# A change to a kernel

A Trainium2 kernel in raw Bass. Each change is traced through the code before it is run; then its result is given, and at the end why.

## The inputs

From the reference program:

~~~python
D_MODEL = 1024
BATCH = 1
SEQ = 512
DEPTH = 1
CHUNK = 64
EPS = 1e-6
NEG = -1e30
SWA_HEADS = 8
SWA_KV_HEADS = 2
SWA_HEAD_DIM = 64
SWA_WINDOW = 128
SWA_WINDOW_CHUNKS = SWA_WINDOW // CHUNK
MLA_HEADS = 8
MLA_Q_RANK = 256
MLA_KV_RANK = 128
MLA_NOPE_DIM = 64
MLA_ROPE_DIM = 32
MLA_V_DIM = 64
MLA_Q_BLOCK = 128
ROPE_THETA = 10000.0
SWA_Q_COLS = SWA_HEADS * SWA_HEAD_DIM
SWA_KV_COLS = SWA_KV_HEADS * SWA_HEAD_DIM
IN_COLS = SWA_Q_COLS + 2 * SWA_KV_COLS + MLA_Q_RANK + MLA_KV_RANK + MLA_ROPE_DIM
D_MIX = SWA_HEADS * SWA_HEAD_DIM + MLA_HEADS * MLA_V_DIM
PEER_HEADS = 8
PEER_N_KEYS = 128
PEER_N_EXPERTS = PEER_N_KEYS * PEER_N_KEYS
PEER_KEY_DIM = 128
PEER_TOPK = 16
PEER_TOKEN_BLOCK = 128
kernel_name = "hybrid_swa_mla_peer_adaln_block"
_drawn_inputs = setup_inputs
def setup_inputs(seed: int = 0) -> dict:
    key = jax.random.key(seed)
    ks = jax.random.split(key, 24)
    f32 = jnp.float32
    L = DEPTH
    def nrm(k, shape, scale):
        return jax.random.normal(k, shape, f32) * scale
    def gain(k, shape):
        return 1.0 + 0.05 * jax.random.normal(k, shape, f32)
    x = jax.random.normal(ks[0], (BATCH, SEQ, D_MODEL), f32)
    c = jax.random.normal(ks[1], (BATCH, D_MODEL), f32)
    positions = (jnp.arange(SEQ, dtype=jnp.int32)[None, :]
                 + jax.random.randint(ks[2], (BATCH, 1), 0, 1024, dtype=jnp.int32))
    return {
        'x': x,
        'c': c,
        'positions': positions,
        'w_ada': nrm(ks[3], (L, D_MODEL, 6 * D_MODEL), 0.5 * D_MODEL ** -0.5),
        'b_ada': nrm(ks[4], (L, 6 * D_MODEL), 0.02),
        'norm1_g': gain(ks[5], (L, D_MODEL)),
        'norm2_g': gain(ks[6], (L, D_MODEL)),
        'w_in': nrm(ks[7], (L, D_MODEL, IN_COLS), D_MODEL ** -0.5),
        'swa_q_norm': gain(ks[8], (L, SWA_HEAD_DIM)),
        'swa_k_norm': gain(ks[9], (L, SWA_HEAD_DIM)),
        'swa_sinks': nrm(ks[10], (L, SWA_HEADS), 1.0),
        'mla_q_a_norm': gain(ks[11], (L, MLA_Q_RANK)),
        'mla_kv_a_norm': gain(ks[12], (L, MLA_KV_RANK)),
        'mla_w_uq': nrm(ks[13], (L, MLA_Q_RANK, MLA_HEADS * (MLA_NOPE_DIM + MLA_ROPE_DIM)), MLA_Q_RANK ** -0.5),
        'mla_w_ukv': nrm(ks[14], (L, MLA_KV_RANK, MLA_HEADS * (MLA_NOPE_DIM + MLA_V_DIM)), MLA_KV_RANK ** -0.5),
        'mla_q_norm': gain(ks[15], (L, MLA_NOPE_DIM + MLA_ROPE_DIM)),
        'mla_k_norm': gain(ks[16], (L, MLA_NOPE_DIM + MLA_ROPE_DIM)),
        'w_out': nrm(ks[17], (L, D_MIX, D_MODEL), D_MIX ** -0.5),
        'peer_w_query': nrm(ks[18], (L, D_MODEL, PEER_HEADS * PEER_KEY_DIM), D_MODEL ** -0.5),
        'peer_sub_keys': nrm(ks[19], (L, PEER_HEADS, 2, PEER_N_KEYS, PEER_KEY_DIM // 2), (PEER_KEY_DIM // 2) ** -0.5),
        'peer_u': nrm(ks[20], (L, PEER_N_EXPERTS, D_MODEL), D_MODEL ** -0.5),
        'peer_v': nrm(ks[21], (L, PEER_N_EXPERTS, D_MODEL), PEER_HEADS ** -0.5),
    }
def setup_inputs(seed=0):
    import zlib
    import numpy as np
    out = dict(_drawn_inputs(seed))
    spreads = {}
    factors = {'norm1_g': 4.591,
     'swa_q_norm': 6.842,
     'swa_k_norm': 7.026,
     'mla_q_a_norm': 8.0,
     'mla_kv_a_norm': 4.289,
     'mla_q_norm': 8.0,
     'mla_k_norm': 8.0,
     'norm2_g': 5.47}
    for name, (base, spread) in spreads.items():
        noise = np.random.default_rng([zlib.crc32(name.encode()), seed]).standard_normal(out[name].shape)
        drawn = base * np.exp(spread * noise) if base else spread * noise
        out[name] = __import__('jax').numpy.asarray(drawn.astype(out[name].dtype))
    for name, factor in factors.items():
        out[name] = (out[name] * factor).astype(out[name].dtype)
    return out
~~~

## The kernel

This version passes the check below. Parts that the changes do not touch are left out, as marked.

~~~python
import concourse.bass as bass
from concourse import mybir
from concourse.alu_op_type import AluOpType as ALU
from contextlib import ExitStack
F32 = mybir.dt.float32
F32R = mybir.dt.float32r
I32 = mybir.dt.int32
U32 = mybir.dt.uint32
ACT = mybir.ActivationFunctionType
X = mybir.AxisListType.X
P = 128
D = 1024
T = 512
KD = D // P
TT = T // P
EPS = 1e-6
# ... lines 17 to 19 left out
MH, NOPE, ROPE, VD = 8, 64, 32, 64
QK = NOPE + ROPE
# ... lines 22 to 29 left out
PH, NK, KTOP, PD = 8, 128, 16, 64
NT = NK
HB = 4
CH = 512
# ... lines 34 to 37 left out
XR = P // XT
TD = ND * P - XT
SLOTS = PH * KTOP
SU = SLOTS + SLOTS // XR
S0, SEARCH, BUILD, GP, GB = 11, 17, P // (2 * HB), 16, 4
NROWS = 7
NC = KTOP // 2 * (KTOP + 1)
MASKED = 1e33
PW = 260
PI2_A, PI2_B, PI2_C = 6.28125, 0.0019350051879882812, 3.019916050e-07
ROUND = 12582912.0
# ... lines 49 to 55 stand in the diff
        def sem(name):
            return ctx.enter_context(nc.semaphore(name))
        BASE = 16512
        END = 229344
        def region(start, entries):
            out, at = [], start
            for name, shape, dt in entries:
                size = 4
                for s in shape[1:]:
                    size *= s
                out.append(nc.alloc_sbuf_tensor_at(name, shape, dt, offset=at))
# ... lines 67 to 77 stand in the diff
        (m_late,), _ = region(at0, [("m_late", [P, 2, 2 * MH, QK], F32)])
        (wlo0, whi0, wlo2), _ = region(at0, [("wlo0", [P, KD, CH], F32R), ("whi0", [P, KD, CH], F32R), ("wlo2", [P, KD, CH], F32R)])
        (oTlo,), _ = region(at1, [("oTlo", [P, KD, T], F32R)])
        (z, qkc, wuq, wukv, kvm, m2, distm, pb, qkT, g_swa, g_cq, g_ckv, g_mla, trig, posq,
         posqf, ss, rz, mss, mrz, nm, sm, rsm, sinks, freq, ropet), _ = region(at2, [
            ("z", [P, TT, IN_COLS], F32), ("qkc", [P, 2, 4, T], F32),
            ("wuq", [P, 2, MH * QK], F32), ("wukv", [P, MH * (NOPE + VD)], F32),
# ... lines 85 to 91 stand in the diff
            ("freq", [P, ROPE // 2], F32), ("ropet", [P, 3, 2 * MH, ROPE // 2], F32)])
        def heads(tt):
            return m2[:, tt, :, :] if tt < 2 else m_late[:, tt - 2, :, :]
# ... lines 95 to 111 left out
        (qpT,), _ = region(at1, [("qpT", [P, PH, T], F32)])
        (h2hi, h2lo), at3 = region(at2, [("h2hi", [P, KD, T], F32R), ("h2lo", [P, KD, T], F32R)])
        (y_more,), _ = region(at2, [("y_more", [P, D], F32)])
        (h2T,), at_h = region(at3, [("h2T", [P, KD, T], F32)])
        (skT, rstd2), at_h = region(at_h, [("skT", [P, PH, NK], F32), ("rstd2", [P, T], F32)])
# ... lines 117 to 123 stand in the diff
            ("sixf", [P, 2, PH, KTOP], F32), ("best", [P, PH, KTOP], F32), ("bi", [P, PH, KTOP], U32),
            ("bia", [P, 2, PH, KTOP], U32), ("qr", [P, 2, PH, KTOP], F32), ("IJW", [P, 3, PH, KTOP], F32),
            ("eW", [P, PH, KTOP], F32), ("eS", [P, PH], F32), ("eR", [P, PH], F32)])
        (eq,), at_q = region(at_t, [("eq", [P, 2, PH, KTOP, KTOP], F32)])
# ... lines 128 to 141 left out
        row_res, _ = region(BASE, [(f"row_res{b}", [P, D], F32) for b in range(4)])
# ... lines 143 to 153 left out
        ps = ctx.enter_context(nc.psum_tensor("ps", [P, 8, 512], F32))
        ada_ps = ps[:, 7, 0:6 * KD]
# ... lines 156 to 160 left out
        keys = nc.dram_tensor("keys", (TT, P, 2 * PH * NK), F32).ap()
        x_in = sem("x_in")
        c_in = sem("c_in")
        small_in = sem("small_in")
        up_in = sem("up_in")
        chunk_in = [sem(f"chunk_in{i}") for i in range(6)]
        chunk_used = [sem(f"chunk_used{i}") for i in range(6)]
        acc_done = sem("acc_done")
        const = sem("const")
# ... lines 170 to 178 stand in the diff
        z_sb = sem("z_sb")
        z_stat = sem("z_stat")
# ... lines 181 to 187 left out
        zq_sb = sem("zq_sb")
# ... lines 189 to 197 left out
        m_ready = sem("m_ready")
        mt_ps = sem("mt_ps")
        mt_sb = sem("mt_sb")
# ... lines 201 to 238 left out
        s_out = [sem(f"s_out{b}") for b in range(2)]
# ... lines 240 to 251 left out
        row_in = [sem(f"row_in{b}") for b in range(NROWS)]
# ... lines 253 to 271 left out
        dve_step = sem("dve_step")
# ... lines 273 to 275 left out
        chunks, slot, place, uses = [], [], {}, [0] * 6
        for kind, j, at in (("ada", 2, 0), ("ada", 3, 1), ("ada", 0, 3), ("ada", 1, 4), ("in", 1, 2), ("in", 2, 0), ("in", 0, 1),
                            ("ada", 4, 3), ("ada", 5, 4), ("ada", 8, 3), ("ada", 9, 4), ("out", 0, 2), ("out", 1, 0),
                            ("ada", 6, 5), ("ada", 7, 5), ("query", 0, 2), ("query", 1, 0), ("ada", 10, 5), ("ada", 11, 5)):
            place[kind, j] = len(chunks)
            chunks.append((kind, weights_of[kind], j, min(CH, weights_of[kind].shape[1] - j * CH)))
# ... lines 282 to 295 stand in the diff
        def heads_of(kind):
            return 2 if kind == "s" else 1
# ... lines 298 to 313 left out
        build_at = {p: S0 + (p - 1) * (SEARCH + BUILD) + SEARCH for p in range(1, TT)}
# ... lines 315 to 322 left out
        row_step = []
# ... lines 324 to 328 left out
        more_at = tail_at + 5 + (SU - SLOTS) // 3
        row_step = row_step[:SLOTS] + [tail_at + 2 + j // 3 for j in range(SU - SLOTS)] + \
# ... lines 331 to 349 left out
        def _(sp):
            def load_chunk(n):
                at, before = slot[n]
                if before:
                    sp.wait_ge(chunk_used[at], before)
                _, w, j, cols = chunks[n]
                sp.dma_start(chunk(n)[:, :, 0:cols],
                             w[:, j * CH:j * CH + cols].rearrange("(k p) n -> p k n", p=P)).then_inc(chunk_in[at], 16)
            sp.dma_start(cT[:], c).then_inc(c_in, 16)
            sp.dma_start(res[:], xT).then_inc(x_in, 16)
# ... lines 360 to 363 left out
            sp.wait_ge(mt_ps, 4 * TT)
            load_chunk(place["out", 1])
            sp.wait_ge(o_sb, NU)
            for n in range(place["ada", 6], place["ada", 10]):
                load_chunk(n)
            sp.wait_ge(mix_ps, KD)
            sp.dma_start(skT[:], sub_keys).then_inc(sk_in, 16)
            def load_tile(m):
                if 3 <= m < NT + 3:
                    sp.wait_ge(*low_done(m - 3))
                elif m >= NT + 3:
                    sp.wait_ge(v_lo, m - NT - 2)
                src = u_tiles[m] if m < NT else v_tiles[m - NT]
                sp.dma_start(raw[m % 3][:], src).then_inc(t_in[m % 3], 16)
# ... lines 378 to 380 left out
            load_chunk(place["ada", 11])
            load_tile(2)
            sp.wait_ge(x1_ready, KD)
# ... lines 384 to 390 stand in the diff
                sp.dma_start(gates[p - 1, :, part_, :], stage[:, part_, :]).then_inc(g_out, 16)
            def load_weights(n):
                if n >= 4:
                    sp.wait_ge(c_mul, n - 3)
                if n % GB == 0:
                    b = n // GB
                    sp.dma_start(gate[b % 2][:], gates[:, :, n:n + GB, :].rearrange("a p i t -> p a i t")).then_inc(gate_in[b % 2], 16)
                sp.wait_ge(a_out[n % 2], 16 * (n // 2 + 2))
                sp.dma_start(act_in[n % 4][:], gelus[n]).then_inc(act_back[n % 4], 16)
            for m in range(3, NT + 2):
                load_tile(m)
                for p in range(1, TT):
                    if m == search_at[p - 1] + 10:
                        sp.wait_ge(s_free, p)
                        sp.wait_ge(s_out[p % 2], 16 * ((p + 1) // 2))
                        sp.dma_start(s[:].rearrange("p a n -> p (a n)"), keys[p]).then_inc(s_in, 16)
# ... lines 407 to 409 left out
                if m == build_at[TT - 1] + 6:
                    sp.wait_ge(more_ready, 1)
                    sp.dma_start(more[0], Ef[P - XT:P, :]).then_inc(more_out, 16)
                    sp.dma_start(more[1], IJW[P - XT:P, 2, :, :].rearrange("p h k -> p (h k)")).then_inc(more_out, 16)
                if m == build_at[TT - 1] + 8:
                    sp.wait_ge(more_out, 32)
                    sp.dma_start(E2[:].bitcast(F32), more[0].rearrange("t (r k) -> (t r) k", r=XR)).then_inc(more_in, 16)
                    sp.dma_start(wg[:, SLOTS:SU], more[1].rearrange("t (r k) -> (t r) k", r=XR)).then_inc(more_in, 16)
                if m == tail_at + 4:
                    sp.wait_ge(oh_used, NGROUPS + 2)
                    sp.wait_ge(g_out, 16 * GP * (ND - 1))
# ... lines 421 to 427 left out
            sp.wait_ge(row_used, 2 * SU)
            sp.dma_start(res[:], x1).then_inc(x1_in, 16)
            for d in range(KD):
                sp.wait_ge(y_sb, d + 1)
                sp.dma_start(outT[d], res[:, d, :]).then_inc(out_done, 16)
# ... lines 433 to 439 stand in the diff
            nc.gpsimd.memset(ident[:], 0.0).then_inc(pool_step, 1)
            pool.wait_ge(pool_step, 1)
            nc.gpsimd.affine_select(out=ident[:], in_=ident[:], compare_op=ALU.not_equal, fill=1.0, base=0,
                                    pattern=[[-1, P]], channel_multiplier=1).then_inc(const, 1)
            def sum_squares(out, squares, ready, done, count):
                for k in range(1, count):
# ... lines 446 to 448 left out
                    nc.gpsimd.tensor_tensor(out, squares[:, 0, :] if k == 1 else out, squares[:, k, :], ALU.add).then_inc(done, 1)
            sum_squares(rstd1, hT, sq1, sq1_sum, KD)
            for tt in range(TT):
# ... lines 452 to 455 left out
                nc.gpsimd.tensor_copy(mk[:, :, NOPE:QK],
                                      z[:, tt, Z_KR:Z_KR + ROPE].unsqueeze(1).to_broadcast([P, MH, ROPE])).then_inc(m_built, 1)
# ... lines 458 to 461 left out
            def gather(g):
# ... lines 463 to 466 left out
                if g >= NROWS:
                    pool.wait_ge(row_used, g - NROWS + 1)
# ... lines 469 to 471 left out
                at = E[:, slot_:slot_ + 1] if slot_ < SLOTS else E2[:, slot_ - SLOTS:slot_ - SLOTS + 1]
                nc.gpsimd.indirect_dma_start(rows[g % NROWS], None, table,
                                             bass.IndirectOffsetOnAxis(ap=at, axis=0)).then_inc(row_in[g % NROWS], 16)
            g = 0
# ... lines 476 to 482 stand in the diff
                gather(g)
                g += 1
        @block.scalar
        def _(act):
            steps = [0]
            def settled(ins):
                steps[0] += 1
                ins.then_inc(act_step, 1)
                act.wait_ge(act_step, steps[0])
            act.sem_inc(gelu_done, 1)
            act.sem_inc(g_sb, 2)
            for b in range(2):
                act.sem_inc(a_out[b], 16)
            act.dma_start(b_cols[:], b_ada).then_inc(small_in, 16)
            act.dma_start(g1[:], norm1_g).then_inc(small_in, 16)
            act.dma_start(g2[:], norm2_g).then_inc(small_in, 16)
            act.dma_start(posq[:], position_cols).then_inc(small_in, 16)
            act.dma_start(g_swa[:, 0, :], swa_q_norm.partition_broadcast(P)).then_inc(small_in, 16)
# ... lines 501 to 516 stand in the diff
            act.dma_start(wuq[:], mla_w_uq.rearrange("(k p) n -> p k n", p=P)).then_inc(up_in, 16)
            act.dma_start(wukv[:], mla_w_ukv).then_inc(up_in, 16)
            def copy_z(n, tt):
                q = z_order.index(n) * TT + tt
                cols = chunks[place["in", n]][3]
# ... lines 522 to 526 left out
                nc.scalar.activation(dst, src, ACT.Copy).then_inc(z_sb, 1)
# ... lines 528 to 545 left out
            nc.scalar.activation(rz[:, :, SH:12], rz[:, :, SH:12], ACT.Sqrt).then_inc(z_sd, 1)
            copy_z(0, 0)
            square_queries(0)
            for tt in range(TT):
                act.wait_ge(zt_ps, tt + 1)
                nc.scalar.activation(kcT[:, :, tt * P:(tt + 1) * P], ps[:, tt, :].rearrange("p (g t) -> p g t", g=4),
                                     ACT.Copy).then_inc(zt_sb, 1)
            def copy_projections(tt):
# ... lines 554 to 556 left out
                nc.scalar.activation(mq[:, 512:768], ps[:, 1, 0:256], ACT.Copy).then_inc(up_sb, 1)
                act.wait_ge(up_ps, 2 * tt + 2)
                nc.scalar.activation(kvm[:, tt, :], ps[:, 2:4, :].rearrange("p a b -> p (a b)"), ACT.Copy).then_inc(up_sb, 1)
# ... lines 560 to 562 left out
            def root_heads(tt):
                act.wait_ge(m_var, tt + 1)
                nc.scalar.activation(mrz[:], mrz[:], ACT.Sqrt).then_inc(m_sd, 1)
            def copy_heads(tt):
# ... lines 567 to 573 stand in the diff
                                     ACT.Copy).then_inc(zq_sb, 1)
            def root_queries(tt):
                act.wait_ge(z_var, 2 + tt)
                nc.scalar.activation(rz[:, tt, 0:SH], rz[:, tt, 0:SH], ACT.Sqrt).then_inc(z_sd, 1)
# ... lines 578 to 588 left out
            root_heads(1)
            act.wait_ge(chunk_used[0], 2)
            copy_projections(2)
# ... lines 592 to 607 stand in the diff
            def exponentials(u):
                kind, b, _, _ = units[u]
                act.wait_ge(biased, u + 1)
# ... lines 611 to 621 left out
            def copy_pt(u):
                kind, b, _, _ = units[u]
# ... lines 624 to 627 left out
                nc.scalar.activation(pt[:, u % 2, slots_, :], ps[:, 4 + u % 2, :].rearrange("p (s q) -> p s q", q=P)[:, slots_, :],
                                     ACT.Copy).then_inc(pt_sb, 1)
            exponentials(0)
            whi, n = parts["out", 0][0], place["out", 0]
            for u in range(NU):
# ... lines 633 to 635 left out
                if u == 16:
                    act.wait_ge(chunk_in[slot[n][0]], 16 * (slot[n][1] + 1))
                    act.wait_ge(chunk_used[1], uses[1])
# ... lines 639 to 644 left out
                if 24 <= u < 24 + KD // 2:
                    nc.scalar.activation(oThi[:, u - 24, :], oT[:, u - 24, :], ACT.Copy).then_inc(o_hi, 1)
            def high_w(key):
                n = place[key]
                act.wait_ge(chunk_in[slot[n][0]], 16 * (slot[n][1] + 1))
                nc.scalar.activation(parts[key][0][:], chunk(n), ACT.Copy).then_inc(w_hi, 1)
            act.wait_ge(o_sb, NU)
# ... lines 652 to 657 stand in the diff
                if k == 4:
                    high_w(("query", 0))
            act.wait_ge(ms2, 1)
            nc.scalar.activation(rstd2[:], ps[:, 5, :], ACT.Sqrt, bias=eps[:], scale=1.0 / D).then_inc(sd2, 1)
            for k in range(KD):
                act.wait_ge(h2_scaled, k + 1)
                nc.scalar.activation(h2hi[:, k, :], h2T[:, k, :], ACT.Identity,
# ... lines 665 to 670 stand in the diff
            def high(m):
                act.wait_ge(t_in[m % 3], 16 * (m // 3 + 1))
# ... lines 673 to 676 left out
                nc.scalar.activation(hi[m % 3][:], raw[m % 3][:], ACT.Copy).then_inc(t_hi, 1)
            act.wait_ge(const, 3)
            act.wait_ge(chunk_used[5], uses[5])
# ... lines 680 to 688 stand in the diff
                last.then_inc(s_copied, 1)
                if p == 0:
# ... lines 691 to 693 left out
            act.sem_inc(gelu_done, 1)
            def gelu(n):
                act.wait_ge(a_ps, n + 1)
                act.wait_ge(a_out[n % 2], 16 * (n // 2 + 1))
                nc.scalar.activation(act_out[n % 2][:], ps[:, DOT_BANKS[n % 2], 0:TD], ACT.Gelu).then_inc(gelu_done, 1)
                act.wait_ge(gelu_done, n + 3)
                act.dma_start(gelus[n], act_out[n % 2][:]).then_inc(a_out[n % 2], 16)
            def weigh_one_hot(p, i, half):
# ... lines 702 to 705 left out
                for t in range(HB):
                    col = (2 * i + half) * HB + t
                    last = nc.scalar.activation(ohW[half][:, t, :], eqI[:, half, t, :], ACT.Copy, scale=wS[:, col:col + 1])
                last.then_inc(ohw_ready, 1)
            def copy_gates(p, i, half):
                q, col = group(p, i, half), (2 * i + half) * HB
                act.wait_ge(oh_used, q + 3)
                nc.scalar.activation(stage[:, :, col:col + HB],
                                     ps[:, 2 + half, :].rearrange("p (t i) -> p i t", t=HB), ACT.Copy).then_inc(g_sb, 1)
# ... lines 715 to 717 left out
            def high_c(n):
# ... lines 719 to 721 left out
                nc.scalar.activation(chi[n % 4][:], cf[n % 2][:], ACT.Copy).then_inc(c_hi, 1)
            high(2)
            for n in range(NT):
                if n >= 1:
                    high(n + 2)
                if n in building:
                    p, i = building[n]
# ... lines 729 to 734 stand in the diff
                        copy_gates(p, i, half)
                    continue
                if n >= NT - 3:
                    high_c(n - (NT - 3))
                gelu(n)
# ... lines 740 to 746 stand in the diff
                if n + 2 < NT:
                    high(NT + n + 2)
# ... lines 749 to 751 left out
        def _(pe):
            def arrived(n):
                at, before = slot[n]
                pe.wait_ge(chunk_in[at], 16 * (before + 1))
            def modulation(j):
                order = prepared.index(j)
                pe.wait_ge(acc_done, order + 1)
                for q in range(CH // P):
                    col = j * (CH // P) + q
# ... lines 761 to 786 stand in the diff
                if tt == 0:
                    arrived(at)
# ... lines 789 to 792 left out
                cols = chunks[at][3]
# ... lines 794 to 801 left out
                if tt == TT - 1:
                    pe.wait_ge(z_ps, q + 1)
                    pe.sem_inc(chunk_used[slot[at][0]], 1)
# ... lines 805 to 814 left out
            def turn_queries(tt):
                pe.wait_ge(zqn_ready, tt + 1)
                if tt == 0:
                    pe.wait_ge(up_sb, 2 * TT)
                for g in range(SG):
                    last = nc.tensor.transpose(ps[:, tt, g * P:(g + 1) * P], z[:, tt, g * P:(g + 1) * P], ident[:])
                last.then_inc(zq_ps, 1)
            pe.wait_ge(up_in, 32)
            pe.wait_ge(zt_sb, TT)
            def project(tt):
                cols = slice(tt * P, (tt + 1) * P)
# ... lines 826 to 837 left out
            def turn_heads(tt):
                pe.wait_ge(m_ready, tt + 1)
                for f in range(4):
                    if 4 * tt + f >= 2:
                        pe.wait_ge(mt_sb, 4 * tt + f - 1)
                    for h in range(4):
                        last = nc.tensor.transpose(ps[0:QK, 4 + f % 2, h * P:(h + 1) * P], heads(tt)[:, 4 * f + h, :], ident[:])
                    last.then_inc(mt_ps, 1)
            project(0)
            z_tile(0, 1)
            project(1)
            z_tile(0, 2)
# ... lines 850 to 866 stand in the diff
                tiles = key_tiles(kind, b)
                keys_ = slice(tiles[0] * P, (b + 1) * P)
# ... lines 869 to 878 left out
            def transposes(u):
                kind, b, _, _ = units[u]
# ... lines 881 to 887 left out
            def values(u):
# ... lines 889 to 893 left out
                for slot, j, _, kb in pt_slots(kind, b):
# ... lines 895 to 898 left out
                        v0 = sub * (NOPE + VD) + NOPE
                        v = kvm[:, kb, v0:v0 + VD]
# ... lines 901 to 908 stand in the diff
                transposes(u)
                if u >= 1:
# ... lines 911 to 982 left out
            def turn_tokens(part, done):
# ... lines 984 to 988 left out
                for k in range(KD):
                    cols = slice(k * P, (k + 1) * P)
                    last = nc.tensor.transpose(x_tok[:, cols], part[:, cols], ident[:])
                last.then_inc(x_tok_ready, 1)
            def dot(n):
# ... lines 994 to 996 left out
                for k in range(KD):
                    cols = slice(k * P, (k + 1) * P)
# ... lines 999 to 1030 left out
            def mix(n):
# ... lines 1032 to 1036 left out
                for d in (1, 2, 3, 6, 7, 4, 5, 0) if n == 0 else range(KD):
# ... lines 1038 to 1043 left out
                    cols = slice(d * P, (d + 1) * P)
# ... lines 1045 to 1053 left out
            for d in range(KD):
                cols = slice(d * P, (d + 1) * P)
# ... lines 1056 to 1061 left out
                if d == 0:
                    pe.wait_ge(row_used, 2 * SU)
                    pe.wait_ge(spread_ready, 1)
                nc.tensor.transpose(ps[:, d, ND * P:T], y_tok[:, cols], ident[:])
                nc.tensor.matmul(ps[:, d, TD:ND * P], y_more[:, cols], spread[:], start=True, stop=True).then_inc(y_ps, 1)
        @block.vector
        def _(dve):
            steps = [0]
            def settled(ins):
                steps[0] += 1
                ins.then_inc(dve_step, 1)
                dve.wait_ge(dve_step, steps[0])
            tt_ = nc.vector.tensor_tensor
# ... lines 1075 to 1077 left out
            def modulate(j):
                n = place["ada", j]
                order = prepared.index(j)
                at, before = slot[n]
                dve.wait_ge(chunk_in[at], 16 * (before + 1))
                if order >= 2:
                    dve.wait_ge(ada_done, ada_order.index(prepared[order - 2]) + 1)
                sums = acc(j)
                settled(nc.vector.tensor_scalar(sums, chunk(n)[:, 0, :], cT[:, 0:1], None, ALU.mult))
                for k in range(1, KD):
                    settled(nc.vector.scalar_tensor_tensor(out=sums, in0=chunk(n)[:, k, :], scalar=cT[:, k:k + 1],
                                                           in1=sums, op0=ALU.mult, op1=ALU.add))
                dve.sem_inc(chunk_used[at], 1)
                dve.sem_inc(acc_done, 1)
            def modulation(piece, chunks_done):
                dve.wait_ge(ada_done, chunks_done)
                cols = slice(piece * KD, (piece + 1) * KD)
                settled(tt_(ada[:, cols], ada_ps[:, cols], b_cols[:, cols], ALU.add))
# ... lines 1096 to 1117 stand in the diff
            settled(nc.vector.tensor_copy(posqf[:], posq[:]))
            for sc in range(2):
                settled(tt_(ang[:, :, sc, :], posqf[:].unsqueeze(2).to_broadcast([P, TT, ROPE // 2]),
                            freq[:].unsqueeze(1).to_broadcast([P, TT, ROPE // 2]), ALU.mult))
# ... lines 1122 to 1132 left out
            for b in range(TT):
# ... lines 1134 to 1136 left out
                settled(nc.vector.scalar_tensor_tensor(out=distm[:, b, k0:256], in0=distm[:, b, k0:256], scalar=-1.0,
                                                       in1=distm[:, b, k0:256], op0=ALU.mult, op1=ALU.max))
                if b:
# ... lines 1140 to 1146 stand in the diff
                nc.vector.tensor_reduce(ss[:, tt, SH:10], zsq_k[:, tt, :].rearrange("p (h d) -> p h d", d=SD), X, ALU.add)
            dve.wait_ge(z_stat, 2 * TT)
            nc.vector.tensor_scalar(rz[:, :, 10:11], ss[:, :, 10:11], 1.0 / QRANK, EPS, ALU.mult, ALU.add)
            settled(nc.vector.tensor_scalar(rz[:, :, 11:12], ss[:, :, 11:12], 1.0 / KVRANK, EPS, ALU.mult, ALU.add))
            nc.vector.tensor_scalar(rz[:, :, SH:10], ss[:, :, SH:10], 1.0 / SD, EPS, ALU.mult, ALU.add).then_inc(z_var, 1)
# ... lines 1152 to 1162 left out
            def sum_queries(tt):
                dve.wait_ge(zq_stat, tt + 1)
                nc.vector.tensor_reduce(ss[:, tt, 0:SH], zsq_q.rearrange("p (h d) -> p h d", d=SD), X, ALU.add).then_inc(zq_summed, 1)
                dve.wait_ge(zq_summed, tt + 1)
                nc.vector.tensor_scalar(rz[:, tt, 0:SH], ss[:, tt, 0:SH], 1.0 / SD, EPS, ALU.mult, ALU.add).then_inc(z_var, 1)
            dve.wait_ge(trig_ready, 1)
            def rope(tt):
# ... lines 1170 to 1182 left out
                tt_(x2, t2, t0, ALU.add).then_inc(m_roped, 1)
            def sum_heads(tt):
                dve.wait_ge(m_sq, tt + 1)
                settled(nc.vector.tensor_reduce(mss[:], msq, X, ALU.add))
                nc.vector.tensor_scalar(mrz[:], mss[:], 1.0 / QK, EPS, ALU.mult, ALU.add).then_inc(m_var, 1)
            def norm_heads(tt):
# ... lines 1189 to 1196 stand in the diff
                zh = z[:, tt, 0:Z_K].rearrange("p (h d) -> p h d", d=SD)
                tt_(zh, zh, rz[:, tt, 0:SH].unsqueeze(2).to_broadcast([P, SH, SD]), ALU.mult).then_inc(zqn_ready, 1)
# ... lines 1199 to 1218 left out
            def bias_and_max(u):
# ... lines 1220 to 1224 left out
                if kind == "s":
# ... lines 1226 to 1232 left out
                    nc.vector.tensor_reduce(nm[:, u % 4, :], pb[:, u % 4, :, k0:257], X, ALU.max, negate=True).then_inc(biased, 1)
# ... lines 1234 to 1236 left out
            def scale_probs(u):
                kind, b, _, _ = units[u]
# ... lines 1239 to 1246 left out
            def copy_out(u):
                kind, b, sub, j0 = units[u]
                dve.wait_ge(o_ps, u + 1)
                cols = slice(b * P, (b + 1) * P)
                if kind == "s":
                    ins = nc.vector.tensor_copy(oT[:, 2 * sub + j0 // 2, cols], ps[:, 3 * (u % 2) + 3, 0:P])
                else:
# ... lines 1254 to 1263 stand in the diff
                    bias_and_max(u + 1)
                scale_probs(u)
# ... lines 1266 to 1268 left out
            copy_out(NU - 1)
            def low_w(key, count):
# ... lines 1271 to 1276 stand in the diff
            low_w(("out", 0), 1)
            low_w(("out", 1), 2)
            modulate(6)
            for m in range(KD):
                dve.wait_ge(mix_ps, m + 1)
                nc.vector.scalar_tensor_tensor(out=res[:, m, :], in0=ps[:, m % 4, :], scalar=ada[:, 2 * KD + m:2 * KD + m + 1],
                                               in1=res[:, m, :], op0=ALU.mult, op1=ALU.add).then_inc(x1_ready, 1)
# ... lines 1284 to 1289 left out
            def low_h2(k):
                dve.wait_ge(h2_hi, k + 1)
                nc.vector.scalar_tensor_tensor(out=h2lo[:, k, :], in0=h2T[:, k, :],
                                               scalar=ada[:, 3 * KD + k:3 * KD + k + 1],
                                               in1=h2hi[:, k, :].bitcast(F32), op0=ALU.add, op1=ALU.subtract).then_inc(h2_split, 1)
# ... lines 1295 to 1304 left out
            dve.sem_inc(ada_read, 1)
# ... lines 1306 to 1379 left out
            def one_hot(p, i, half):
                q, col = group(p, i, half), (2 * i + half) * HB
# ... lines 1382 to 1487 left out
            for d in range(KD):
                dve.wait_ge(y_ps, NT - 2 + d + 1)
                nc.vector.scalar_tensor_tensor(out=res[:, d, :], in0=ps[:, d, :], scalar=ada[:, 5 * KD + d:5 * KD + d + 1],
                                               in1=res[:, d, :], op0=ALU.mult, op1=ALU.add).then_inc(y_sb, 1)
def kernel(**inputs):
# ... lines 1493 to 1496 left out
    def cols(v):
        return np.ascontiguousarray(v.reshape(-1, P).T)
    sent = {
# ... lines 1500 to 1502 left out
        "position_cols": cols(a["positions"][0]),
        "w_ada": a["w_ada"][0], "b_ada": cols(a["b_ada"][0]),
        "norm1_g": cols(a["norm1_g"][0]), "norm2_g": cols(a["norm2_g"][0]),
        "w_in": a["w_in"][0],
# ... lines 1507 to 1513 stand in the diff
        "u_rows": a["peer_u"][0],
        "v_tiles": a["peer_v"][0].reshape(NT, P, D),
    }
    sent = {n: np.ascontiguousarray(v) for n, v in sent.items()}
# ... lines 1518 to 1524 left out
~~~

## The check

Each version is built for the chip and then run in the instruction-level simulator with its race detector on. The run must end, and the outputs must be finite and agree with the reference within bounds. A version can fail by a data race, a semaphore race, a deadlock, NaN or inf, wrong values, a read of memory that it has not written, or a refusal by the build. The simulator fills memory that was never written with NaN and refuses most reads of bytes that still belong to an earlier tile.

## Change 1, to the kernel above

~~~diff
--- before.py
+++ after.py
@@ -49,7 +49,7 @@
 def slope(h):
     return 2.0 ** (-8.0 * (h + 1) / SH)
 def build(nc, xT, c, positions, position_cols, w_ada, b_ada, norm1_g, norm2_g, w_in, swa_q_norm, swa_k_norm,
-          swa_sinks, mla_q_a_norm, mla_kv_a_norm, mla_w_uq, mla_w_ukv, mla_q_norm, mla_k_norm,
+          swa_sinks, mla_q_a_norm, mla_kv_a_norm, mla_w_uq, mla_w_ukv, mla_norms,
           w_out, peer_w_query, sub_keys, u_tiles, u_rows, v_tiles, outT):
     ctx = ExitStack()
     with ctx:
@@ -67,11 +67,11 @@
                 at += (size + 31) // 32 * 32
             assert at <= END, (name, at - END)
             return out, at
-        (res, ident, ones, iota, cT, b_cols, ada, g1, g2, gs, eps), at0 = region(BASE, [
+        (res, ident, ones, iota, cT, b_cols, ada, g1, g2, gs, eps, spent), at0 = region(BASE, [
             ("res", [P, KD, T], F32),
             ("ident", [P, P], F32), ("ones", [P, P], F32), ("iota", [P, P], F32),
             ("cT", [P, KD], F32), ("b_cols", [P, 6 * KD], F32), ("ada", [P, 6 * KD], F32),
-            ("g1", [P, KD], F32), ("g2", [P, KD], F32), ("gs", [P, KD], F32), ("eps", [P, 1], F32)])
+            ("g1", [P, KD], F32), ("g2", [P, KD], F32), ("gs", [P, KD], F32), ("eps", [P, 1], F32), ("spent", [P, 3], F32)])
         ring, at1 = region(at0, [(f"ring{i}", [P, KD, CH], F32) for i in range(3)])
         (hT,), at2 = region(at1, [("hT", [P, KD, T], F32)])
         (oT,), _ = region(at1, [("oT", [P, KD, T], F32)])
@@ -85,7 +85,7 @@
             ("kvm", [P, TT, MH * (NOPE + VD)], F32), ("m2", [P, 2, 2 * MH, QK], F32),
             ("distm", [P, TT, 256], F32), ("pb", [P, 4, 2, PW], F32), ("qkT", [P, 2 * MH, T], F32),
             ("g_swa", [P, SH + SKV, SD], F32), ("g_cq", [P, QRANK], F32), ("g_ckv", [P, KVRANK], F32),
-            ("g_mla", [P, 2, QK], F32), ("trig", [P, TT, 2, ROPE // 2], F32), ("posq", [P, TT], I32),
+            ("g_mla", [P, 2], F32), ("trig", [P, TT, 2, ROPE // 2], F32), ("posq", [P, TT], I32),
             ("posqf", [P, TT], F32), ("ss", [P, TT, 12], F32), ("rz", [P, TT, 12], F32),
             ("mss", [P, 2 * MH], F32), ("mrz", [P, 2 * MH], F32), ("nm", [P, 4, 2], F32),
             ("sm", [P, 4, 2], F32), ("rsm", [P, 4, 2], F32), ("sinks", [P, SH], F32),
@@ -117,7 +117,8 @@
         (whi1,), _ = region(at_h, [("whi1", [P, KD, CH], F32R)])
         (oThi,), _ = region(at2, [("oThi", [P, KD, T], F32R)])
         (sout0, sout1), at_h = region(at_h, [("sout0", [P, 2 * PH, NK], F32), ("sout1", [P, 2 * PH, NK], F32)])
-        sout = (sout0, sout1)
+        (sout2,), _ = region(at0, [("sout2", [P, 2 * PH, NK], F32)])
+        sout = (None, sout1, sout0, sout2)
         (accs_late,), at_a = region(at_h, [("accs_late", [P, 2, CH], F32)])
         (s, sv, six, sixf, best, bi, bia, qr, IJW, eW, eS, eR), at_t = region(at3, [
             ("s", [P, 2 * PH, NK], F32), ("sv", [P, 2, PH, KTOP], F32), ("six", [P, 2, PH, KTOP], U32),
@@ -170,9 +171,13 @@
         sq1 = sem("sq1")
         sq1_sum = sem("sq1_sum")
         ms1 = sem("ms1")
+        eps_ready = sem("eps_ready")
         sd1 = sem("sd1")
         ada_done = sem("ada_done")
         ada_read = sem("ada_read")
+        ada_row = sem("ada_row")
+        ada_row_sb = sem("ada_row_sb")
+        shift_ready = sem("shift_ready")
         h_scaled = sem("h_scaled")
         h_ready = sem("h_ready")
         z_ps = sem("z_ps")
@@ -282,14 +287,19 @@
             slot.append((at, uses[at]))
             uses[at] += 1
         ada_order = [j for kind, _, j, _ in chunks if kind == "ada"]
-        direct = [ada_order[1]]
+        direct = [ada_order[1], ada_order[3]]
         prepared = [j for j in ada_order if j not in direct]
         def acc(j):
             return (accs_late if j in (6, 7, 10, 11) else accs)[:, prepared.index(j) % 2, :]
+        def row_ps(j):
+            return ps[0:1, 4 + direct.index(j), :]
+        def ada_rows(j):
+            at = T * (1 + direct.index(j))
+            return pb[:].rearrange("p a j k -> p (a j k)")[0:1, at:at + CH]
         def chunk(n):
             at = slot[n][0]
             return ring[at][:] if at < 3 else spare[at - 3]
-        NSMALL = 12
+        NSMALL = 11
         units = [("s", b, kv, j) for b in range(TT) for kv in range(SKV) for j in (0, 2)] + \
                 [("m", b, h, 0) for b in range(TT) for h in range(MH)]
         NU = len(units)
@@ -384,7 +394,7 @@
             sp.dma_start(x1, res[:]).then_inc(x1_out, 16)
             for p in range(1, TT):
                 sp.wait_ge(s_copied, p + 1)
-                sp.dma_start(keys[p], sout[p % 2][:].rearrange("p a n -> p (a n)")).then_inc(s_out[p % 2], 16)
+                sp.dma_start(keys[p], sout[p][:].rearrange("p a n -> p (a n)")).then_inc(s_out[p % 2], 16)
             def send_gates(p, part):
                 sp.wait_ge(g_sb, p * 2 * BUILD + 2)
                 part_ = slice(part * (NT // GP), (part + 1) * (NT // GP))
@@ -433,7 +443,7 @@
             sp.wait_ge(out_done, 16 * KD)
         @block.gpsimd
         def _(pool):
-            nc.gpsimd.memset(eps[:], EPS)
+            nc.gpsimd.memset(eps[:], EPS).then_inc(eps_ready, 1)
             nc.gpsimd.memset(ones[:], 1.0).then_inc(const, 1)
             nc.gpsimd.iota(iota[:], pattern=[[1, P]], base=0, channel_multiplier=0,
                            allow_small_or_imprecise_dtypes=True).then_inc(const, 1)
@@ -476,7 +486,8 @@
             for m in range(NT):
                 if m not in own_low:
                     low_u(m)
-                while g < 2 * SU and (row_step[g - NROWS] <= m - 2 if g >= NROWS else m >= S0 + 3 + g):
+                most = g + (1 if m < build_at[1] else 3)
+                while g < min(2 * SU, most) and (row_step[g - NROWS] <= m - 2 if g >= NROWS else m >= S0 + 3 + g):
                     gather(g)
                     g += 1
             while g < 2 * SU:
@@ -501,16 +512,21 @@
             act.dma_start(g_swa[:, SH, :], swa_k_norm.partition_broadcast(P)).then_inc(small_in, 16)
             act.dma_start(g_cq[:], mla_q_a_norm.partition_broadcast(P)).then_inc(small_in, 16)
             act.dma_start(g_ckv[:], mla_kv_a_norm.partition_broadcast(P)).then_inc(small_in, 16)
-            act.dma_start(g_mla[:, 0, :], mla_q_norm.partition_broadcast(P)).then_inc(small_in, 16)
-            act.dma_start(g_mla[:, 1, :], mla_k_norm.partition_broadcast(P)).then_inc(small_in, 16)
+            act.dma_start(g_mla[0:QK, :], mla_norms).then_inc(small_in, 16)
             act.dma_start(sinks[:], swa_sinks.partition_broadcast(P)).then_inc(small_in, 16)
             act.dma_start(posk_i, positions.partition_broadcast(P)).then_inc(small_in, 16)
+            act.wait_ge(eps_ready, 1)
+            nc.scalar.activation(spent[:, 0:1], eps[:], ACT.Sqrt)
             act.wait_ge(x_in, 16)
             for k in range(KD):
                 nc.scalar.activation(hT[:, k, :], res[:, k, :], ACT.Square).then_inc(sq1, 1)
             act.wait_ge(const, 1)
             act.wait_ge(ms1, 1)
             nc.scalar.activation(rstd1, ps[:, 6, :], ACT.Sqrt, bias=eps[:], scale=1.0 / D).then_inc(sd1, 1)
+            for j in direct:
+                act.wait_ge(ada_row, direct.index(j) + 1)
+                nc.scalar.activation(ada_rows(j), row_ps(j), ACT.Copy).then_inc(ada_row_sb, 1)
+            act.wait_ge(shift_ready, 1)
             for k in range(KD):
                 act.wait_ge(h_scaled, k + 1)
                 nc.scalar.activation(hT[:, k, :], hT[:, k, :], ACT.Identity, bias=ada[:, k:k + 1]).then_inc(h_ready, 1)
@@ -567,7 +583,8 @@
                 for f in range(4):
                     act.wait_ge(mt_ps, 4 * tt + f + 1)
                     nc.scalar.activation(qkT[0:QK, 4 * f:4 * f + 4, tt * P:(tt + 1) * P],
-                                         ps[0:QK, 4 + f % 2, :].rearrange("p (h t) -> p h t", h=4), ACT.Copy).then_inc(mt_sb, 1)
+                                         ps[0:QK, 4 + f % 2, :].rearrange("p (h t) -> p h t", h=4), ACT.Copy,
+                                         scale=g_mla[0:QK, 0:1] if f < 2 else 1.0).then_inc(mt_sb, 1)
             def copy_queries(tt):
                 act.wait_ge(zq_ps, tt + 1)
                 nc.scalar.activation(qTs[:, :, tt * P:(tt + 1) * P], ps[:, tt, :].rearrange("p (g t) -> p g t", g=SG),
@@ -592,16 +609,17 @@
             root_queries(2)
             copy_heads(0)
             copy_projections(3)
+            copy_heads(1)
             square_heads(2)
             root_heads(2)
             copy_z(0, 3)
             square_queries(3)
             square_heads(3)
-            copy_heads(1)
-            for tt in range(3):
+            for tt in range(2):
                 copy_queries(tt)
             root_queries(3)
             root_heads(3)
+            copy_queries(2)
             copy_heads(2)
             copy_queries(3)
             copy_heads(3)
@@ -652,6 +670,7 @@
             for k in range(KD // 2, KD):
                 nc.scalar.activation(oThi[:, k, :], oT[:, k, :], ACT.Copy).then_inc(o_hi, 1)
             high_w(("out", 1))
+            nc.scalar.activation(spent[:, 1:2], eps[:], ACT.Sqrt)
             for k in range(KD):
                 act.wait_ge(x1_ready, k + 1)
                 nc.scalar.activation(h2T[:, k, :], res[:, k, :], ACT.Square).then_inc(sq2, 1)
@@ -665,6 +684,7 @@
                                      bias=ada[:, 3 * KD + k:3 * KD + k + 1])\
                     .then_inc(h2_hi, 1)
             high_w(("query", 1))
+            nc.scalar.activation(spent[:, 2:3], eps[:], ACT.Gelu)
             for h in range(PH):
                 act.wait_ge(qp_ps, h + 1)
                 nc.scalar.activation(qpT[:, h, :], ps[:, h % 4, :], ACT.Copy).then_inc(qp_sb, 1)
@@ -680,9 +700,7 @@
             act.wait_ge(h2_split, KD)
             for p in range(TT):
                 act.wait_ge(key_ps, p + 1)
-                if p == 3:
-                    act.wait_ge(s_out[1], 16)
-                to = s if p == 0 else sout[p % 2]
+                to = s if p == 0 else sout[p]
                 for f in range(4):
                     last = nc.scalar.activation(to[:, 4 * f:4 * f + 4, :],
                                                 ps[:, 4 * (1 - p % 2) + f, :].rearrange("p (a n) -> p a n", n=NK), ACT.Copy)
@@ -729,6 +747,8 @@
                     for half in range(2):
                         weigh_one_hot(p, i, half)
                     gelu(n)
+                    if i == 0 and p == 1:
+                        act.wait_ge(s_out[1], 32)
                     if i == 0 and p >= 2:
                         act.wait_ge(g_out, 16 * GP * (p - 1))
                     for half in range(2):
@@ -740,7 +760,7 @@
                 for p in range(TT):
                     if n == search_at[p] + (9 if p == 0 else 14):
                         weights(p)
-                if n == more_at:
+                if n == more_at + 1:
                     act.wait_ge(row_used, SU)
                     nc.scalar.activation(cc[:], aa[:], ACT.Gelu).then_inc(aa_gelu, 1)
             for n in range(NT):
@@ -761,26 +781,31 @@
                     last = nc.tensor.matmul(ada_ps[:, col:col + 1], acc(j)[:, q * P:(q + 1) * P],
                                             ones[:, 0:1], start=True, stop=True)
                 last.then_inc(ada_done, 1)
-            def modulation_direct(j):
+            def modulation_row(j):
                 n = place["ada", j]
                 arrived(n)
+                for k in range(KD):
+                    last = nc.tensor.matmul(row_ps(j), cT[:, k:k + 1], chunk(n)[:, k, :], start=(k == 0), stop=(k == KD - 1))
+                last.then_inc(ada_row, 1)
+            def modulation_turned(j):
+                pe.wait_ge(ada_row_sb, direct.index(j) + 1)
                 for q in range(CH // P):
                     col = j * (CH // P) + q
-                    for k in range(KD):
-                        last = nc.tensor.matmul(ada_ps[:, col:col + 1], chunk(n)[:, k, q * P:(q + 1) * P], cT[:, k:k + 1],
-                                                start=(k == 0), stop=(k == KD - 1))
+                    last = nc.tensor.matmul(ada_ps[:, col:col + 1], ada_rows(j)[:, q * P:(q + 1) * P], ones[0:1, 0:1],
+                                            start=True, stop=True)
                 last.then_inc(ada_done, 1)
-                pe.wait_ge(ada_done, ada_order.index(j) + 1)
-                pe.sem_inc(chunk_used[slot[n][0]], 1)
+                pe.sem_inc(chunk_used[slot[place["ada", j]][0]], 1)
             pe.sem_inc(oh_used, 2)
             pe.wait_ge(const, 3)
             pe.wait_ge(c_in, 16)
-            modulation(ada_order[0])
             pe.wait_ge(sq1_sum, KD - 1)
             nc.tensor.matmul(ps[:, 6, :], ones[:], rstd1, start=True, stop=True).then_inc(ms1, 1)
-            modulation_direct(ada_order[1])
+            modulation_row(ada_order[1])
+            modulation(ada_order[0])
+            modulation_turned(ada_order[1])
+            modulation_row(ada_order[3])
             modulation(ada_order[2])
-            modulation(ada_order[3])
+            modulation_turned(ada_order[3])
             def z_tile(n, tt):
                 at = place["in", n]
                 q = z_order.index(n) * TT + tt
@@ -850,17 +875,12 @@
             project(2)
             turn_heads(0)
             project(3)
+            turn_heads(1)
             z_tile(0, 3)
-            turn_heads(1)
-            for tt in range(3):
-                turn_queries(tt)
-            turn_heads(2)
-            turn_queries(3)
-            turn_heads(3)
-            pe.wait_ge(mt_sb, 4 * TT)
-            pe.wait_ge(zq_sb, TT)
             def scores(u):
                 kind, b, sub, j0 = units[u]
+                if u == 0:
+                    pe.wait_ge(zq_sb, 2)
                 if u >= 3:
                     pe.wait_ge(exp_done, u - 2)
                 q = slice(b * P, (b + 1) * P)
@@ -901,8 +921,15 @@
                     last = nc.tensor.matmul(ps[64 * half:64 * half + 64, 3 * (u % 2) + 3, 0:P], v, pt[:, u % 2, slot, :],
                                             start=(kb == tiles[0]), stop=(kb == tiles[-1]))
                 last.then_inc(o_ps, 1)
+            for tt in range(3):
+                turn_queries(tt)
+            turn_heads(2)
             scores(0)
             scores(1)
+            turn_queries(3)
+            turn_heads(3)
+            pe.wait_ge(mt_sb, 4 * TT)
+            pe.wait_ge(zq_sb, TT)
             for u in range(NU):
                 if u + 2 < NU:
                     scores(u + 2)
@@ -1096,22 +1123,23 @@
             dve.wait_ge(c_in, 16)
             modulate(prepared[0])
             reverse(rstd1, sd1)
-            for j in prepared[1:3]:
-                modulate(j)
+            modulate(prepared[1])
             dve.wait_ge(small_in, 16 * NSMALL)
-            modulation(1, 4)
+            modulation(1, 2)
             settled(nc.vector.scalar_tensor_tensor(out=gs[:], in0=ada[:, KD:2 * KD], scalar=1.0, in1=g1[:],
                                                    op0=ALU.add, op1=ALU.mult))
-            modulation(0, 4)
             for k in range(KD):
                 nc.vector.scalar_tensor_tensor(out=hT[:, k, :], in0=res[:, k, :], scalar=gs[:, k:k + 1], in1=rstd1,
                                                op0=ALU.mult, op1=ALU.mult).then_inc(h_scaled, 1)
+                if k == 5:
+                    modulation(0, 4)
+                    dve.sem_inc(shift_ready, 1)
             for f in range(ROPE // 2):
                 last = nc.vector.memset(freq[:, f:f + 1], ROPE_THETA ** (-2.0 * f / ROPE))
             settled(last)
-            tt_(g_mla[:, 0, :], g_mla[:, 0, :], g_mla[:, 1, :], ALU.mult)
+            tt_(g_mla[0:QK, 0:1], g_mla[0:QK, 0:1], g_mla[0:QK, 1:2], ALU.mult)
             settled(tt_(g_swa[:, 0, :], g_swa[:, 0, :], g_swa[:, SH, :], ALU.mult))
-            nc.vector.tensor_scalar(g_mla[:, 0, :], g_mla[:, 0, :], QK ** -0.5, None, ALU.mult)
+            settled(nc.vector.tensor_scalar(g_mla[0:QK, 0:1], g_mla[0:QK, 0:1], QK ** -0.5, None, ALU.mult))
             settled(nc.vector.tensor_scalar(g_swa[:, 0, :], g_swa[:, 0, :], SD ** -0.5, None, ALU.mult))
             nc.vector.tensor_copy(g_swa[:, 1:SKV, :], g_swa[:, 0, :].unsqueeze(1).to_broadcast([P, SKV - 1, SD]))
             nc.vector.tensor_copy(posk, posk_i)
@@ -1140,7 +1168,7 @@
                     nc.vector.memset(distm[0:64, b, 0:64], MASKED)
                     nc.vector.memset(distm[64:128, b, 0:128], MASKED)
                 settled(nc.vector.memset(distm[0:64, b, 192:256], MASKED))
-            for j in prepared[3:7]:
+            for j in prepared[2:6]:
                 modulate(j)
             for tt in range(TT):
                 dve.wait_ge(z_stat, tt + 1)
@@ -1189,8 +1217,7 @@
                 dve.wait_ge(m_sd, tt + 1)
                 m = heads(tt)
                 settled(nc.vector.reciprocal(mrz[:], mrz[:]))
-                settled(tt_(m, m, mrz[:].unsqueeze(2).to_broadcast([P, 2 * MH, QK]), ALU.mult))
-                tt_(m[:, 0:MH, :], m[:, 0:MH, :], g_mla[:, 0, :].unsqueeze(1).to_broadcast([P, MH, QK]), ALU.mult).then_inc(m_ready, 1)
+                tt_(m, m, mrz[:].unsqueeze(2).to_broadcast([P, 2 * MH, QK]), ALU.mult).then_inc(m_ready, 1)
             def norm_queries(tt):
                 dve.wait_ge(z_sd, 2 + tt)
                 settled(nc.vector.reciprocal(rz[:, tt, 0:SH], rz[:, tt, 0:SH]))
@@ -1254,10 +1281,6 @@
                     rows = slice(64 * (sub % 2), 64 * (sub % 2) + 64)
                     ins = nc.vector.tensor_copy(oT[rows, 4 + sub // 2, cols], ps[rows, 3 * (u % 2) + 3, 0:P])
                 ins.then_inc(o_sb, 1)
-            for piece in (2, 4):
-                modulation(piece, 8)
-            settled(nc.vector.scalar_tensor_tensor(out=gs[:], in0=ada[:, 4 * KD:5 * KD], scalar=1.0, in1=g2[:],
-                                                   op0=ALU.add, op1=ALU.mult))
             bias_and_max(0)
             for u in range(NU):
                 if u + 1 < NU:
@@ -1271,6 +1294,10 @@
                 dve.wait_ge(w_hi, count)
                 whi, wlo = parts[key]
                 tt_(wlo[:], chunk(place[key]), whi[:].bitcast(F32), ALU.subtract).then_inc(w_split, 1)
+            for piece in (2, 4):
+                modulation(piece, 8)
+            settled(nc.vector.scalar_tensor_tensor(out=gs[:], in0=ada[:, 4 * KD:5 * KD], scalar=1.0, in1=g2[:],
+                                                   op0=ALU.add, op1=ALU.mult))
             for k in range(KD):
                 dve.wait_ge(o_hi, k + 1)
                 tt_(oTlo[:, k, :], oT[:, k, :], oThi[:, k, :].bitcast(F32), ALU.subtract).then_inc(o_split, 1)
@@ -1507,7 +1534,7 @@
         "swa_q_norm": a["swa_q_norm"][0], "swa_k_norm": a["swa_k_norm"][0], "swa_sinks": a["swa_sinks"][0],
         "mla_q_a_norm": a["mla_q_a_norm"][0], "mla_kv_a_norm": a["mla_kv_a_norm"][0],
         "mla_w_uq": a["mla_w_uq"][0], "mla_w_ukv": a["mla_w_ukv"][0],
-        "mla_q_norm": a["mla_q_norm"][0], "mla_k_norm": a["mla_k_norm"][0],
+        "mla_norms": np.stack([a["mla_q_norm"][0], a["mla_k_norm"][0]], 1),
         "w_out": a["w_out"][0], "peer_w_query": a["peer_w_query"][0],
         "sub_keys": a["peer_sub_keys"][0].transpose(1, 3, 0, 2).reshape(P, PH, NK),
         "u_tiles": a["peer_u"][0].reshape(NT, P, KD, P).transpose(0, 3, 2, 1).reshape(NT, P, D),
~~~

### Trace

1. Hunks in diff order.
 - `mla_q_norm`/`mla_k_norm` become `mla_norms`.
 - `spent [P,3]` is added after `eps`.
 - `g_mla` shrinks to `[P,2]`.
 - `sout` becomes `(None, sout1, sout0, sout2)`, with `sout2` at `at0`.
 - New semaphores are `eps_ready`, `ada_row`, `ada_row_sb` and `shift_ready`.
 - `direct` has two chunks, with `row_ps` in banks 4 and 5 and `ada_rows` in `pb`. `NSMALL` becomes 11.
 - SP sends `keys[p]` from `sout[p]`.
 - Pool limits gathers per step.
 - ACT gains three table-warming activations, row copies, `shift_ready`, a scaled `copy_heads` and a new order. It loses the `p == 3` wait and gains `s_out[1] >= 32`. `more_at` moves by one.
 - PE gets row modulation and a new order of heads, queries and scores.
 - DVE uses `modulation(1, 2)`, moves `modulation(0, 4)` and moves pieces 2 and 4.

2. Is the new input shaped correctly? `np.stack([q, k], 1)` gives [96,2], and `g_mla[0:QK, :]` is [96,2]. Seven printed DMAs precede `g_mla`: `b_cols`, `g1`, `g2`, `posq`, `g_swa` twice and `g_cq`. `g_ckv`, `g_mla`, `sinks` and `posk_i` follow, which makes 11. `NSMALL = 11` matches.

3. Do the warming activations read written bytes? `memset(eps[:], EPS).then_inc(eps_ready, 1)` precedes ACT's `wait_ge(eps_ready, 1)`. The three columns of `spent` are never read. Space: `spent` pads to 32 bytes, while `g_mla` goes from 768 bytes to a padded 32. The remaining growth is small.

4. Does the gain folding keep the values? The row norm is per token and head, while the gain is per feature. After the transpose, features are partitions, so `scale=g_mla[0:QK, 0:1]` is per feature. `f < 2` covers heads 0 to 7, the query half. The product and the `QK ** -0.5` step are each separated by `settled`: the first `tt_` is followed by a settled `g_swa` operation on the same counter. That wait targets the later instruction on a FIFO engine. The settled scale then precedes all `m_ready` increments, so ACT's later read is ordered.

5. Does the early modulation deadlock? `ada_order` starts 2, 3, 0, 1, so `direct = [3, 1]` and `prepared = [2, 0, 4, 5, 8, 9, ...]`. PE runs row 3, modulation 2 (`ada_done` 1), turned 3 (2), row 1, modulation 0 (3) and turned 1 (4). ACT copies row 3 after `sd1`, then row 1, and only then waits for `shift_ready`. DVE's `modulation(1, 2)` needs chunks 2 and 3, which is the right pair. `modulation(0, 4)` at `k == 5` needs turned 1, and ACT reaches that copy without `shift_ready`. This closes without a cycle.

6. Are the row operands legal and in bounds? `row_ps` is [1,512] fp32, one bank. `ada_rows` covers elements 512 to 1535 of the 2080 in `pb`. The turning matmul contracts one partition with `ones[0:1, 0:1]`. `chunk_used` rises after `ada_row_sb`, so the row matmuls have finished reading the ring.

7. Can PE write bank 7 while DVE reads it? DVE's `modulation(1, 2)` reads `ada_ps[:, 8:16]` in bank 7 after two `ada_done`. PE next writes columns 0 to 3 of that bank in `modulation(ada_order[2])`, whose wait is `acc_done >= 2`. DVE gives that increment in `modulate(prepared[1])`, before its read. The old wait of 4 covered all four chunks. The Trainium skill on PSUM says that engines meeting in one bank and quadrant collide even at disjoint columns. PE first runs eight 512-column matmuls of row 1, so in time DVE's short read usually ends first, but no semaphore orders it. This stays open as a bank hazard that depends on timing; the bytes differ.

8. Do the reordered heads and queries close? PE runs `turn_queries(0..2)`, `turn_heads(2)`, two scores, `turn_queries(3)` and `turn_heads(3)`. ACT runs `copy_heads(1)` earlier, then queries 0 and 1, roots, query 2, heads 2, query 3 and heads 3. ACT's `copy_queries(2)` needs only PE's third turn. `zq_sb >= 2` before score 0 is met by the two early copies. The score banks and DVE's order here are left out, and no cycle shows in the printed lines.

9. Key buffers. Before, ACT had `if p == 3: act.wait_ge(s_out[1], 16)`, which held copy 3, hence `s_copied`, hence the `keys[3]` DMA, until the `keys[1]` DMA had finished. The new code drops that wait because `sout[3]` is a separate buffer. What else did the wait order? SP runs, for p = 1, 2, 3, `wait_ge(s_copied, p + 1)` and a DMA incrementing `s_out[p % 2]`. Both p = 1 and p = 3 add 16 to `s_out[1]`, and nothing now keeps the second from being issued while the first is in flight.

10. Who waits on those increments? The load of `keys[1]` at `m == search_at[0] + 10` has `sp.wait_ge(s_out[p % 2], 16 * ((p + 1) // 2))`, that is `s_out[1] >= 16`. For p = 2 it is `s_out[0] >= 16`, with one producer. For p = 3 it is `s_out[1] >= 32`, the total. Only p = 1 is partial. Both DMAs were issued earlier on SP.

11. Does another line prove that `keys[1]` landed? `s_free >= 1` concerns the buffer `s`. The tile waits concern `t_in` and low parts, of tiles that SP loads after `keys[1]`; whether those counts also show that `keys[1]` landed is not traced here. ACT's new `wait_ge(s_out[1], 32)` stands at `i == 0 and p == 1` of building, where `build_at[1] = 11 + 17 = 28`. It guards `copy_gates`, not SP's load. The Trainium skill on DMA says that issue on one queue does not order completion, and that two in-flight DMAs sharing one semaphore let a partial wait pass early. If it passes early here, SP's load can also read `keys[1]` too soon. This likely follows to a failure that does not need a particular data value.

12. Remaining places. Pool's cap leaves later gathers to the final `while g < 2 * SU`, so the count is complete. ACT's `more_at + 1` only delays. Pieces 2 and 4 are read after attention, and their `ada_done` wait of 8 is already met by then.

13. Ranking. The `s_out[1] >= 16` wait has two producers, and it likely reads as a semaphore race. The bank 7 overlap is earlier but has disjoint bytes and a wide time gap. The forecast is a report of a semaphore race, with a bank conflict as the next possibility.

Verdict before the run: it fails with a semaphore race (chance of passing: 27 in 100).

### Result

The version failed with a data race.

~~~text
PsumBankConflict: PSUM bank conflict (core 0): DVE READ(ps) and the earlier PE WRITE(ps) both use PSUM bank 7, partitions 0-31, and nothing orders them: the earlier instruction is PE instruction #29 and engine DVE is only synchronized with PE instructions through #17.
Prior Instruction I-5848 :  PE Matmult out=[dt.float32@ps_set+3587:[[4096, 128], [1, 1]]] in=[dt.float32@ones_51_set:[[128, 128], [1, 1]], dt.float32@m2_76_set+1920:[[3072, 128], [1, 128]]] start_tensor_calc=True stop_tensor_calc=True tile_size=(128, 128) tile_position=(0, 0)  update:S[ada_done]++1
Current Instruction I-14632 : DVE TensorTensor wait:S[ada_done]>=2 out=[dt.float32@ada_55_set+8:[[48, 128], [1, 8]]] in=[dt.float32@ps_set+3592:[[4096, 128], [1, 8]], dt.float32@b_cols_54_set+8:[[48, 128], [1, 8]]] op=AluOpType.add  update:S[dve_step]++1
~~~

## Trying a fix

Step 7: PE #29, the last write of `modulation(ada_order[2])`, meets DVE's `ada_done>=2` read in bank 7; DVE knows PE through #17. PE needs a semaphore raised after `modulation(1, 2)`. For steps 9 to 11, SP also holds `keys[3]` until `s_out[1]` reaches 16.

~~~diff
--- before.py
+++ after.py
@@ -179,4 +179,5 @@
         ada_row_sb = sem("ada_row_sb")
         shift_ready = sem("shift_ready")
+        scale_read = sem("scale_read")
         h_scaled = sem("h_scaled")
         h_ready = sem("h_ready")
@@ -395,4 +396,6 @@
             for p in range(1, TT):
                 sp.wait_ge(s_copied, p + 1)
+                if p == 3:
+                    sp.wait_ge(s_out[1], 16)
                 sp.dma_start(keys[p], sout[p][:].rearrange("p a n -> p (a n)")).then_inc(s_out[p % 2], 16)
             def send_gates(p, part):
@@ -805,4 +808,5 @@
             modulation_turned(ada_order[1])
             modulation_row(ada_order[3])
+            pe.wait_ge(scale_read, 1)
             modulation(ada_order[2])
             modulation_turned(ada_order[3])
@@ -1127,4 +1131,5 @@
             dve.wait_ge(small_in, 16 * NSMALL)
             modulation(1, 2)
+            dve.sem_inc(scale_read, 1)
             settled(nc.vector.scalar_tensor_tensor(out=gs[:], in0=ada[:, KD:2 * KD], scalar=1.0, in1=g1[:],
                                                    op0=ALU.add, op1=ALU.mult))
~~~

DVE's settled add finishes before `scale_read` rises, and PE writes bank 7 again only after it. DVE's read needs only the two `ada_done` increments PE gave earlier, so no cycle arises. The later read at 4 precedes the next `acc_done`. The SP wait orders both producers of `s_out[1]` without changing totals. One more semaphore is needed. The main risk is a hidden fault in the left-out lines: the users of the bytes under `sout2`, or DVE's order around the moved heads. Chance of passing: 66 in 100.

The patched version passed the check.

The run confirms that ordering DVE's read before PE's next bank 7 writes cures the conflict; the patched version was not run on a chip. "DVE's read needs only the two `ada_done` increments" is false: `dve.wait_ge(small_in, 16 * NSMALL)` precedes it. ACT issues those DMAs before its first wait on PE, so this wait closes no cycle. PE gives up overlap with that read, and SP may hold later commands for `keys[1]`. The `s_out` hunk was not tested alone. The forecast's risk rests on left-out lines.

## Why change 1 failed

The rule goes by bank and 32-partition quadrant, not by bytes, as the message and the Trainium skill's PSUM page agree. A wait on `acc_done` lets PE write once DVE has prepared the sums; it says nothing of a read that DVE makes later.

Before the change, `modulation(1, 4)` and `modulation(0, 4)` read after all four chunks were written, and the next chunk needed `modulate(prepared[3])`, which DVE ran after both reads. On a chip, if the two overlap, that page gives `PSUM_COLLISION` and wrong reads even at disjoint columns (not run).

The trace in hindsight. Step 7 found the exact pair, then step 13 ranked it below `s_out` because of "disjoint bytes and a wide time gap". Neither excuse holds. The page that step 7 cited makes disjoint columns irrelevant. The gap was assumed: the eight matmuls of `modulation_row(ada_order[3])` stand before the `pe.wait_ge(acc_done, order + 1)` that asks for 2 and do not wait for that second increment, so they may be finished when it comes. A check for missing order needs no overlap in time anyway.

Steps 9 to 11 forecast a semaphore race on `s_out[1]`. No run reported one: the first stopped at the bank conflict, and the patched version has the added SP wait. So the runs do not bear out step 11's "follows to a failure". Two DMAs in flight on one semaphore are, by the page that step 11 cited, a hazard on a chip where a wait asks for less than their total and nothing else has shown that the earlier one landed (not run); the SP wait keeps these two from being in flight together.

Step 2 has a slip that changes nothing: eight DMAs, `g_ckv` among them, precede `g_mla`, not seven; the total of 11 is right.

To carry over. When a wait is lowered so that a PSUM read starts earlier, list every later access by another engine to that bank and quadrant and find the wait that holds it until the read ends; other columns or a likely gap in time do not replace it.
